# A change to a kernel

A Trainium2 kernel in Tile. Each change is traced through the code before it is run; then its result is given, and at the end why.

## The inputs

From the reference program:

~~~python
D_MODEL = 1024
BATCH = 1
SEQ = 2048
DEPTH = 2
DEC_BATCH = 8
DEC_SEQ = 1
PAST_LEN = 16384
PAGE_SIZE = 128
N_EVEN = (DEPTH + 1) // 2
N_ODD = DEPTH // 2
CONV_CH = D_MODEL // 2
CONV_K = 31
DN_HEAD_DIM = 128
DN_HEADS = (D_MODEL // 2) // DN_HEAD_DIM
DN_WIDTH = DN_HEADS * DN_HEAD_DIM
QKV_CH = 3 * DN_WIDTH
SC_K = 4
DN_CHUNK = 64
EVEN_IN = 3 * CONV_CH + QKV_CH + DN_WIDTH + 2 * DN_HEADS
EVEN_MIX = CONV_CH + DN_WIDTH
EVEN_SPLITS = (CONV_CH, 2 * CONV_CH, 3 * CONV_CH, 3 * CONV_CH + QKV_CH,
               3 * CONV_CH + QKV_CH + DN_WIDTH, 3 * CONV_CH + QKV_CH + DN_WIDTH + DN_HEADS)
POOL_WINDOWS = (2, 4, 8, 16)
POOL_WIDTH = D_MODEL
POOL_GROUP = POOL_WIDTH // len(POOL_WINDOWS)
POOL_BUF = max(POOL_WINDOWS) - 1
N_MEM = 256
XA_HEADS = 4
XA_HEAD_DIM = D_MODEL // XA_HEADS
XA_WIDTH = XA_HEADS * XA_HEAD_DIM
EPS = 1e-6
kernel_name = 'hybrid_conformer_deltanet_pool_decoder_step'
_first_inputs = setup_inputs
_narrow_inputs = setup_inputs
~~~

The reference program's inputs, by name, type and shape:

~~~text
x_prompt: float32 [1, 2048, 1024]
x_sample: float32 [8, 1, 1024]
state_conv_a: float32 [1, 8, 30, 512]
state_qkv_conv: float32 [1, 8, 3, 1536]
state_delta: float32 [1, 8, 4, 128, 128]
state_pool: float32 [1, 8, 15, 1024]
cache_mem_k: float32 [2, 8, 256, 4, 256]
cache_mem_v: float32 [2, 8, 256, 4, 256]
mem_prompt: float32 [1, 256, 1024]
norm_mix: float32 [2, 1024]
norm_xattn: float32 [2, 1024]
norm_final: float32 [1024]
w_in_even: float32 [1, 1024, 3592]
w_out_even: float32 [1, 1024, 1024]
dw_w: float32 [1, 31, 512]
dw_b: float32 [1, 512]
ln_a_g: float32 [1, 512]
ln_a_b: float32 [1, 512]
sc_w: float32 [1, 4, 1536]
a_log: float32 [1, 4]
dt_bias: float32 [1, 4]
dn_norm_g: float32 [1, 128]
w_in_odd: float32 [1, 1024, 2048]
w_pool: float32 [1, 4, 256, 256]
b_pool: float32 [1, 4, 256]
pool_scale: float32 [1, 1024]
w_out_odd: float32 [1, 1024, 1024]
w_xq: float32 [2, 1024, 1024]
w_xk: float32 [2, 1024, 1024]
w_xv: float32 [2, 1024, 1024]
w_xo: float32 [2, 1024, 1024]
~~~

## The kernel

This version passes the check below. Parts that the changes do not touch are left out, as marked.

~~~python
from contextlib import contextmanager
import numpy as np
import concourse.bass as bass
import concourse.tile as tile
from concourse import mybir
F32 = mybir.dt.float32
F32R = mybir.dt.float32r
I32 = mybir.dt.int32
AF = mybir.ActivationFunctionType
ALU = mybir.AluOpType
AX = mybir.AxisListType
PSUM = bass.MemoryType.PSUM
DRAM = bass.MemoryType.DRAM
SEQ = 2048
NS = 8
NT = SEQ + NS
EPS = 1e-6
DT = [(0, 512), (512, 512), (1024, 512), (1536, 260), (1796, 260)]
def fsz(ap):
    n = 1
    for s in ap.shape[1:]:
        n *= s
    return n
class Pool:
    def __init__(self, F, p, bufs, base):
        self.F, self.p, self.bufs, self.hist, self.base = F, p, bufs, {}, base
        self.names = []
    def tile(self, shape, dtype, tag=None, name=None, bufs=None):
        kw = {}
        if tag is not None:
            kw["tag"] = tag
        if bufs is not None:
            kw["bufs"] = bufs
        h = self.hist.setdefault(tag or name, [])
        if len(h) >= (bufs or self.bufs):
            self.F.flush(h[0])
        t = self.p.tile(shape, dtype, name=name, **kw)
        self.names.append(t.tensor.name)
        self.F.slot[t.tensor.name] = self.base
        h.append(t.tensor.name)
        if len(h) > (bufs or self.bufs):
            self.F.slot[t.tensor.name] = self.F.last.get(h.pop(0), self.base)
        return t
class Flow:
    LIM = (1500.0, 3500.0, 1e9)
    VIS = {"pe": 130.0, "act": 190.0, "dve": 130.0, "pool": 110.0}
    def __init__(self, nc, tc):
        self.nc, self.tc = nc, tc
        self.rel = {}
        self.t = {"pe": 0.0, "act": 0.0, "dve": 0.0, "pool": 0.0, "sync": 0.0, "gpsimd": 0.0, "scalar": 0.0}
        self.hw = self.ring = 0.0
        self.tick, self.cold, self.cols = 0, True, 0.0
        self.cur = self.t0 = 0.0
        self.tasks = []
        self.wr, self.rd, self.last, self.slot = {}, {}, {}, {}
        self.hand = {}
        self.pend = {}
    @contextmanager
    def tile_pool(self, name, bufs, **kw):
        key = kw.get("space")
        with self.tc.tile_pool(name=name, bufs=bufs, **kw) as p:
            q = Pool(self, p, bufs, self.rel.get(key, 0.0))
            yield q
            for n in list(self.pend):
                if n in self.pend and not self.pend[n][0].isdisjoint(q.names):
                    self.flush(n)
        self.rel[key] = max([self.rel.get(key, 0.0)] + [self.last.get(n, 0.0) for n in q.names])
    @staticmethod
    def region(ap):
        a, o = ap.ap, ap.offset
        n = ap.tensor.name
        if ap.space == DRAM or a[0][0] == 0:
            return n, -1, 1, o, o + sum((c - 1) * abs(s) for s, c in a)
        p, f = divmod(o, a[0][0])
        return n, p, p + a[0][1] - 1, f, f + sum((c - 1) * abs(s) for s, c in a[1:])
    @staticmethod
    def hits(lst, r, skip=None):
        _, p0, p1, f0, f1 = r
        t = 0.0
        for q0, q1, g0, g1, tm, e in lst:
            if tm > t and q0 <= p1 and p0 <= q1 and g0 <= f1 and f0 <= g1 and e != skip:
                t = tm
        return t
    def ready(self, ins, outs, eng):
        t = 0.0
        for r in ins:
            t = max(t, self.hits(self.wr.get(r[0], ()), r))
        for r in outs:
            n = r[0]
            if r[1] < 0:
                continue
            t = max(t, self.hits(self.wr.get(n, ()), r, eng if eng == "pe" else None), self.hits(self.rd.get(n, ()), r))
            t = max(t, self.slot.get(n, 0.0))
        return t
    def mark(self, ins, outs, eng, end, seen):
        for r in ins:
            lst = self.rd.setdefault(r[0], [])
            lst.append(r[1:] + (end, eng))
            if len(lst) > 48:
                del lst[:16]
            self.last[r[0]] = max(self.last.get(r[0], 0.0), end)
        for r in outs:
            self.hand.setdefault(r[0], set()).add(eng)
            lst = self.wr.setdefault(r[0], [])
            if len(lst) > 24:
                lst[:] = [x for x in lst if not (r[1] <= x[0] and x[1] <= r[2] and r[3] <= x[2] and x[3] <= r[4])][-40:]
            lst.append(r[1:] + (seen, eng))
            self.last[r[0]] = max(self.last.get(r[0], 0.0), seen)
        self.cur = max(self.cur, seen)
    def _op(self, eng, cost, outs, ins, ins_=None):
        ins = [self.region(x) for x in ins if x is not None and not isinstance(x, (int, float))]
        outs = [self.region(x) for x in outs if x is not None]
        if self.pend:
            for r in outs:
                self.flush(r[0])
            for r in ins:
# ... lines 117 to 154 left out
    def move(self, out, in_, scale=None):
        n = fsz(out)
        if self.t["act"] + n / 1.2 + self.act_cost(in_, 1.0 if scale is None else scale) <= self.t["dve"] + n / 0.96 + 68:
            self.copy(out, in_, scale=1.0 if scale is None else scale)
        elif scale is None:
            self.vcopy(out, in_)
        else:
            self.ts(out, in_, scale, ALU.mult)
    def rows(self, out, in_, f):
        k, n = out.shape[1], out.shape[2]
        if self.t["act"] + k * (n / 1.2 + self.act_cost(in_, f)) <= self.t["dve"] + k * n / 0.96 + 68:
            for h in range(k):
                self.copy(out[:, h, :], in_[:, h, :], scale=f[:, h:h + 1])
        else:
            self.tt(out, in_, f.unsqueeze(2).to_broadcast([128, k, n]), ALU.mult)
    def ve(self, n, w=0.0):
        return "pool" if max(self.t["pool"], self.t0) + n * 2.1 + 160 < max(self.t["dve"], self.t0) + n / 0.96 + 68 + w else "dve"
    def _e(self, eng):
        return self.nc.vector if eng == "dve" else self.nc.gpsimd
    def tt(self, out, a, b, op, eng="dve"):
        self._op(eng, fsz(out) / 0.96 + 68 if eng == "dve" else fsz(out) * 2.1 + 160, [out], [a, b])
        self._e(eng).tensor_tensor(out=out, in0=a, in1=b, op=op)
    def stt(self, out, a, s, b, op0, op1, accum=None, eng="dve", dep=0):
        c = 68 if isinstance(s, float) else 130
        self._op(eng, fsz(out) / 0.96 + c if eng == "dve" else fsz(out) * 2.1 + 160, [out, accum], [a, s, b])
        kw = {} if accum is None else {"accum_out": accum}
        self._e(eng).scalar_tensor_tensor(out=out, in0=a, scalar=s, in1=b, op0=op0, op1=op1, **kw)
    def ts(self, out, a, s1, op0, s2=None, op1=None, eng="dve"):
        c = 68 + sum(62 for s in (s1, s2) if s is not None and not isinstance(s, float))
        r = 0.96 if a.space == PSUM else 1.92
        self._op(eng, fsz(out) / r + c if eng == "dve" else fsz(out) * 1.2 + 100, [out], [a, s1, s2])
        if s2 is None:
            self._e(eng).tensor_scalar(out=out, in0=a, scalar1=s1, scalar2=None, op0=op0)
        else:
            self._e(eng).tensor_scalar(out=out, in0=a, scalar1=s1, scalar2=s2, op0=op0, op1=op1)
    def vcopy(self, out, in_, eng="dve"):
        self._op(eng, fsz(out) / 1.3 + 65, [out], [in_])
        self._e(eng).tensor_copy(out=out, in_=in_)
    def recip(self, out, in_):
        self._op("dve", fsz(out) / 0.96 + 68, [out], [in_])
        self.nc.vector.reciprocal(out=out, in_=in_)
    def red(self, out, in_, op):
        self._op("dve", fsz(in_) / 0.96 + 68, [out], [in_])
        self.nc.vector.tensor_reduce(out=out, in_=in_, axis=AX.X, op=op)
    def select(self, out, in_, **kw):
        self._op("pool", fsz(out) / 0.5 + 100, [out], [in_])
        self.nc.gpsimd.affine_select(out=out, in_=in_, **kw)
    def memset(self, ap, v, eng="pool"):
        self._op(eng, fsz(ap) / 0.96 + 65, [ap], [])
        self._e(eng).memset(ap, v)
    def flush(self, name):
        for n in list(self.pend):
            if n in self.pend and name in self.pend[n][0]:
                for a in self.pend.pop(n)[2]:
                    self._dma(*a)
    def emit(self):
        for n in list(self.pend):
            if n in self.pend and self.pend[n][1] <= self.t["pe"]:
                self.flush(n)
    def dma(self, out, in_, eng="sync"):
        load = in_.space == DRAM or out.space != DRAM
        here, there = (out, in_) if load else (in_, out)
        ni, no = here.tensor.name, there.tensor.name
        if self.pend:
            if load:
                self.flush(ni)
                self.flush(no)
            elif ni in self.pend and self.pend[ni][3]:
                self.flush(ni)
        t = self.ready([self.region(in_)], [self.region(out)], eng)
        if t > self.t["pe"]:
            names, t0, args, _ = self.pend.get(ni, (set(), 0.0, [], load))
            self.pend[ni] = names | {ni, no}, max(t, t0), args + [(out, in_, eng, t)], load
            if load:
                nb = 4
                for _, c in out.ap:
                    nb *= c
                self.cur = max(self.cur, max(t + 1125.0, self.ring) + nb / 360.0 + 900.0)
            else:
                self.cur = max(self.cur, t + 2000.0)
            return
        self._dma(out, in_, eng, t)
    def _dma(self, out, in_, eng, t):
        ri, ro = [self.region(in_)], [self.region(out)]
        if eng == "sync" and out.space == DRAM and self.hand.get(in_.tensor.name) == {"act"}:
            eng = "scalar"
        s = max(self.t[eng], t, self.ready(ri, ro, eng))
        nb = 4
        for _, c in out.ap:
            nb *= c
        if eng == "scalar":
            s = max(s, self.t["act"])
            self.t["act"] = self.t[eng] = g = s + 360
        elif eng == "gpsimd":
            s = max(s, self.t["pool"])
            self.t["pool"] = self.t[eng] = g = s + 1060
        else:
            self.t[eng] = s + 50
            s = max(s, self.hw)
            self.hw = g = s + 475
        x = max(g + 650, self.ring)
        self.ring = x + nb / 360.0
        self.mark(ri, ro, "dma", self.ring, self.ring + 900)
        getattr(self.nc, eng).dma_start(out=out, in_=in_)
    def split(self, hi, lo, src, eng="dve", scale=1.0):
        self.copy(hi, src, scale=scale)
        self.tt(lo, src, hi.bitcast(F32), ALU.subtract, eng=eng)
    def spawn(self, gen, hi=1, front=False):
        item = [gen, 0.0, int(hi), None]
        i = 0
        while i < len(self.tasks) and (self.tasks[i][2] > item[2] or not front and self.tasks[i][2] == item[2]):
            i += 1
        self.tasks.insert(i, item)
    def now(self):
        self.cur = self.t0 = self.t["pe"]
    def _step(self, item):
        self.now()
        try:
            w = next(item[0])
        except StopIteration:
            self.tasks.remove(item)
            return
        item[1] = self.cur
        item[3] = w
    def pump(self):
        moved = True
        while moved:
            moved = False
            if self.pend:
                self.emit()
            for item in self.tasks:
                if item[1] > self.t["pe"] or item[3] is not None and not item[3]():
                    continue
                if max(self.t["act"], self.t["dve"]) - self.t["pe"] > self.LIM[item[2]]:
                    continue
                self._step(item)
                moved = True
                break
    def until(self, cond):
        n = 0
        while not cond():
            self.t["pe"] += 100.0
            n += 1
            assert n < 100000, "nothing makes the condition true"
            yield
    def run(self, dense=None):
        if dense is not None:
            for _ in dense:
                self.pump()
                self.now()
    def drain(self):
        while self.tasks or self.pend:
            if not self.tasks:
                for n in list(self.pend):
                    self.flush(n)
                break
            n = len(self.tasks)
            self.pump()
            if not self.tasks:
                break
            ready = [i[1] for i in self.tasks if i[3] is None or i[3]()]
            assert ready, "side tasks wait on each other"
            t = min(ready)
            self.t["pe"] = max(self.t["pe"] + 50.0, t)
class Res:
    def __init__(self, n):
        self.n = n
    def ok(self):
        return self.n > 0
    def take(self):
        assert self.n > 0
        self.n -= 1
    def give(self):
        self.n += 1
NX = 12
NRAW = 3
NMORE = 2
XGAP, XSTART = 1000.0, 8
def rsqrt(F, pool, y, x, n, tag, eng="dve"):
    t = pool.tile([128, n], F32, tag=tag + "rt", name="rt", bufs=1)
    sh = pool.tile([128, n], I32, tag=tag + "i", name="ri", bufs=1)
    F._op("dve", 71, [sh], [x])
    F.nc.vector.tensor_single_scalar(out=sh, in_=x.bitcast(I32), scalar=1, op=ALU.logical_shift_right)
    F.ts(y.bitcast(I32), sh, -1.0, ALU.mult, float(0x5F3759DF), ALU.add)
    for _ in range(3):
        F.tt(t, y, y, ALU.mult, eng=eng)
        F.stt(t, t, -0.5, x, ALU.mult, ALU.mult, eng=eng)
        F.stt(y, t, 1.5, y, ALU.add, ALU.mult, eng=eng)
def token_rstd(F, C, pool, ppool, acc, n, scale, tag):
    ncn = (n + 127) // 128
    ps = ppool.tile([128, 512], F32, tag="bg", name="ps_ss")
    for c in range(ncn):
        F.mm(ps[:, c * 64:(c + 1) * 64], acc[:, c * 128:(c + 1) * 128], C.ones[:, 0:64])
    x = pool.tile([128, ncn], F32, tag=tag + "x", name="ms")
    F.ts(x, ps[:, 0:ncn * 64].rearrange("p (c o) -> p c o", o=64)[:, :, 0], scale, ALU.mult, EPS, ALU.add)
    r = pool.tile([128, ncn], F32, tag=tag + "r", name="rstd", bufs=5)
    rsqrt(F, pool, r, x, ncn, tag)
    return r
def spread(F, C, pool, ppool, r, n, tag, dg=None):
    ncn = (n + 127) // 128
    if dg is None:
        dg = pool.tile([128, ncn * 128], F32, tag=tag + "dg", name="dg")
    for c in range(ncn):
        F.ts(dg[:, c * 128:(c + 1) * 128], C.ident, r[:, c:c + 1], ALU.mult)
    yield
    ps = ppool.tile([128, 512], F32, tag="bg", name="ps_bc")
    F.mm(ps[:, 0:n], C.ones, dg[:, 0:n])
    return ps
def ceil128(n):
    return (n + 127) // 128 * 128
def mm3_steps(F, out, K, w, x):
    (wh, wl), (xh, xl) = w, x
    i, n = 0, 3 * K
    for a, b in ((wh, xh), (wh, xl), (wl, xh)):
        for k in range(K):
            F.mm(out, a(k), b(k), start=(i == 0), stop=(i == n - 1))
            i += 1
            if i % 4 == 0:
                yield
def wk(t, k=8):
    return t.rearrange("p (k c) -> p k c", k=k)
def split_steps(F, hi, lo, src):
    F.copy(hi, src)
    yield
    F.tt(lo, src, hi.bitcast(F32), ALU.subtract)
    yield
class Ring:
    def __init__(self, F, pool, n, raw, width=1024, lw=512, tag="r"):
        self.F, self.pool, self.n, self.nraw, self.width, self.lw, self.tag = F, pool, n, raw, width, lw, tag
        self.parts = width // lw
        self.src, self.first = [], {}
        self.tiles, self.raw, self.when, self.freed = {}, {}, {}, set()
        self.nl = self.ready = 0
        self.lo = lambda n: "dve"
        self.where, self.prev = [[pool, n]], None
        self.more = None
    def add(self, name, srcs, g=None, eng="sync"):
        self.first[name] = len(self.src)
        self.src += [(s, g, eng) for s in srcs]
    def has(self, name, i):
        i += self.first[name]
        return self.ready > i and self.when.get(i, 0.0) <= self.F.t["pe"]
    def get(self, name, i):
        return self.tiles[self.first[name] + i]
    def free(self, name, i):
        self.tiles.pop(self.first[name] + i)
        self.freed.add(self.first[name] + i)
    def place(self, i):
        i %= self.n
        for p, k in self.where:
            if i < k:
                return p, k
            i -= k
    def can(self, i):
        if i < self.n and self.prev and i < self.prev.n:
            return len(self.prev.src) + i - self.prev.n in self.prev.freed
        return (i < self.n or i - self.n in self.freed) and self.place(i)[0] is not None
    def ahead(self):
        if self.more and self.nl < self.more[2] * self.parts:
            return self.nraw + self.more[1]
        return self.nraw
    def load(self):
        s, g, eng = self.src[self.nl // self.parts]
        h = self.nl % self.parts
        p, n = self.pool, self.nraw
        if self.more and self.nl < self.more[2] * self.parts:
            k = self.nl % (n + self.more[1])
            p, n = (p, n) if k < n else self.more[:2]
        r = p.tile([128, self.lw], F32, tag=self.tag + "raw", name="rraw", bufs=n)
        if len(s.shape) == 3 and self.parts > 1:
            self.F.dma(r, s[h], eng=eng)
        elif len(s.shape) == 3:
            self.F.dma(r.rearrange("p (e c) -> p e c", e=s.shape[0]), s.rearrange("e p c -> p e c"), eng=eng)
        else:
            self.F.dma(r, s[:, self.lw * h:self.lw * h + self.lw], eng=eng)
        self.raw[self.nl] = r, self.F.cur
# ... lines 431 to 433 left out
        F, m = self.F, self.parts
# ... lines 435 to 482 left out
def gates(F, C, cp, tp, bgp, D, st):
    ba = st.ba
    def t(name, shape=(128, 4, 17)):
        return tp.tile(list(shape), F32, name=name)
# ... lines 487 to 490 left out
    F.act(e, bl, AF.Exp, scale=-1.0)
# ... lines 492 to 498 left out
    F.act(e, e, AF.Exp, scale=-1.0)
# ... lines 500 to 514 left out
    pc = bgp.tile([128, 512], F32, tag="bg", name="ps_gc")
# ... lines 516 to 522 left out
    st.done.add("gates")
def phase1(F, C, I, D, st, P, R, mmp, bgp, loaders, mix, hp):
# ... lines 525 to 546 left out
        ps = mmp.tile([128, 512], F32, tag="mm", name="ps_mm")
# ... lines 548 to 552 left out
    with F.tile_pool(name="x1", bufs=1, side="right") as xp:
# ... lines 554 to 587 left out
        def squares():
            for t, (o, n) in enumerate(DT):
                acc = xp.tile([128, ceil128(n)], F32, tag="acc", name="acc")
# ... lines 591 to 603 left out
                sums[t] = token_rstd(F, C, xp, bgp, acc, n, 1.0 / 1024, "n")
                yield
        def norms():
            for t, (o, n) in enumerate(DT):
                yield lambda: t in sums and (t < 4 or "kv" in sums)
                dg = xp.tile([128, 512], F32, tag="dg", name="dg", bufs=1)
                bc = yield from spread(F, C, xp, bgp, sums[t], n, "n", dg)
# ... lines 611 to 672 left out
        def ba2(u, pa):
            yield
            ps = bgp.tile([128, 512], F32, tag="bg", name="ps_ba")
# ... lines 676 to 685 left out
        F.spawn(memory(), 2, front=True)
        F.spawn(loaders, 2, front=True)
# ... lines 688 to 774 left out
        qdone.add((b, t))
    fin = {"z": fin_z, "gate": fin_gate, "val": fin_val, "sg": fin_sg, "qkv": fin_qkv}
    def dense_main():
        i = 2
        for m in main[1:]:
            (kind, b), n = m[0], len(m)
            if kind == "gate" and b > 1:
                yield from F.until(lambda: (b - 2, 1) in cdone)
            for t in range(5):
                for j, (kind, b) in enumerate(m):
                    yield from F.until(lambda: R.has("w", i + j) and (kind != "qkv" or t == 4 or rfree.ok()))
                    yield from group(R.get("w", i + j), t, kind, b)
                    if t == 4:
                        R.free("w", i + j)
                if m is main[-1]:
                    if t:
                        P.close(f"h{t}")
                    st.done.add(f"h{t}")
            i += n
            if (kind, b) == ("z", 3):
                st.done.add("z")
    def tail():
        yield lambda: len(qdone) == 48 and "gates" in st.done
        P.close("b1")
        F.spawn(mix(P("m2", 1, side="right")), 2)
        yield lambda: len(cdone) == 8 and "mix" in st.done
        P.close("m2", "a1")
        st.done.add("tail")
    F.spawn(gates(F, C, None, bp, bgp, D, st), 1)
    F.spawn(tail(), 2)
    F.run(dense_main())
    P.close("so")
    st.done.add("so")
class Pools:
    def __init__(self, F):
        self.F, self.open = F, {}
    def __call__(self, name, bufs, **kw):
        self.open[name] = c = self.F.tile_pool(name=name, bufs=bufs, **kw)
        return c.__enter__()
    def close(self, *names):
        for n in names:
            self.open.pop(n).__exit__(None, None, None)
class Fill:
    def __init__(self, F, P, prev, mmp, I, D, C):
        self.F, self.P, self.mmp, self.D, self.C, self.wp = F, P, mmp, D, C, None
        self.units = [(l, hd, w) for l in range(2) for hd in range(4) for w in range(2)]
        R = self.R = Ring(F, prev.pool, 3, prev.nraw, 1024, 512, prev.tag)
        R.prev = prev
        self.RK = Ring(F, None, 2, 1, 512, 512, "k")
        for l, hd, which in self.units:
            e = slice(2 * hd, 2 * hd + 2)
            self.RK.add((l, hd, which), [(D.mv if which else D.mk)[l][2 * hd:2 * hd + 2]])
            R.add((l, hd, which), [I["w_xo" if which else "w_xqT"][l, e][:, :, 512 * f:512 * f + 512] for f in range(2)])
    def begin(self):
        self.wp = self.P("w2", 2, side="right")
        RK = self.RK
        RK.pool = RK.where[0][0] = self.wp
        yield from RK.loader()
    def run(self):
        F, R, D, C, mmp = self.F, self.R, self.D, self.C, self.mmp
        yield from F.until(lambda: self.wp is not None)
        RK, wp = self.RK, self.wp
        for i, u in enumerate(self.units):
            l, hd, which = u
            yield from F.until(lambda: RK.has(u, 0))
            kh, kl = (x.rearrange("p (e m) -> p e m", e=2) for x in RK.get(u, 0))
            for f in range(2):
                yield from F.until(lambda: R.has(u, f))
                w = R.get(u, f)
                for d2 in range(2):
                    g = wp.tile([128, 512], F32, tag="gv", name="gv", bufs=2)
                    ps = mmp.tile([128, 512], F32, tag="mm", name="ps_mm")
                    yield from F.until(lambda: F.slot.get(ps.tensor.name, 0.0) <= F.t["pe"] + 300.0)
                    if which == 0:
                        for j in range(2):
                            d = 256 * d2 + 128 * j
                            n = 0
                            for a, b in ((0, kh), (0, kl), (1, kh)):
                                for e in range(2):
                                    F.mm(ps[:, 256 * j:256 * j + 256], w[a][:, 512 * e + d:512 * e + d + 128], b[:, e, :],
                                         start=(n == 0), stop=(n == 5))
                                    n += 1
                        yield
                        for j in range(2):
                            db = 2 * d2 + j
                            c = slice(256 * j, 256 * j + 256)
                            F.move(g[:, c], ps[:, c], scale=C.g_x[:, l, 4 * f + db:4 * f + db + 1])
                        F.dma(D.G[l][4 * f + 2 * d2:4 * f + 2 * d2 + 2, :, hd * 256:hd * 256 + 256].rearrange("j p m -> p j m"),
                              g.rearrange("p (j m) -> p j m", j=2))
                    else:
                        n = 0
                        for a, b in ((kh, 0), (kh, 1), (kl, 0)):
                            for e in range(2):
                                F.mm(ps, a[:, e, 128 * d2:128 * d2 + 128], w[b][:, 512 * e:512 * e + 512], start=(n == 0), stop=(n == 5))
                                n += 1
                        yield
                        F.move(g, ps)
                        c = hd * 256 + 128 * d2
                        F.dma(D.VW[l][4 * f:4 * f + 4, :, c:c + 128].rearrange("j p m -> p j m"), g.rearrange("p (j c) -> p j c", j=4))
                    F.now()
                R.free(u, f)
            RK.free(u, 0)
def phase2(F, C, I, D, st, P, fill, hp, mmp, bgp, after):
    cq = sq = dx = lp = None
    left = {}
    def ps4():
        return bgp.tile([128, 4, 128], F32, tag="bg", name="ps_bg")
    def ps8():
        return bgp.tile([128, 8, 64], F32, tag="bg", name="ps_bg")
    def big(tag, bufs):
        return sq.tile([128, 4, 128], F32, tag=tag, name=tag, bufs=bufs)
    def small(tag, first, n, shape=(128, 4, 128)):
        i = left[tag] = left.get(tag, -1) + 1
        return hp.tile(list(shape), F32, tag=f"h{first + i % n}", name=tag, bufs=1)
    hu = {}
    def room(tag, n):
        q, b = (dx, 2) if n % 8 in (4, 5) else (cq, SL - 2)
        if tag == "A":
            return q.tile([128, 2, 4, 128], F32, tag=tag, name=tag, bufs=b // 2)
        return q.tile([128, 4, 128], F32, tag=tag, name=tag, bufs=b)
    SL = 8
    slots, vfree = Res(SL), Res(3)
    nxt = [0]
    done = {"A": set(), "T": set(), "L": set(), "S": {-1}, "N": set(), "P": set(), "U": set()}
    inext = [0]
    NL, NI, NP = 1, 1, 3
    m16 = C.m16
    gate = {n: getattr(st, n).rearrange("p (h c) -> p h c", h=4) for n in ("gc", "egc", "ekd", "gl")}
    qkv = D.qkv.rearrange("(x h) p t -> x p h t", x=3)
    zv = D.z.rearrange("h p t -> p h t")
    class HU:
        pass
    def prep(n):
        yield lambda: nxt[0] == n and cq and (n < 4 or dx) and slots.n >= 2 - n % 2 and (n < SL or n // 2 - (SL+1)//2 in done["T"])
        nxt[0] += 1
        slots.take()
        X = hu[n] = HU()
        X.ia = cq.tile([64, 16, 16], F32, tag="a16", name="a16", bufs=(SL + 1) // 2) if n % 2 == 0 else hu[n - 1].ia
        X.A2 = room("A", n) if n % 2 == 0 else hu[n - 1].A2
        X.A = X.A2[:, n % 2]
        tok = slice(128 * n, 128 * n + 128)
# ... lines 916 to 971 left out
        F.cur = t
# ... lines 973 to 976 left out
        done["A"].add(n)
# ... lines 978 to 991 left out
        done["P"].add(n)
    def inv16(t):
        yield lambda: inext[0] == t and done["A"] >= {2 * t, 2 * t + 1} and (t < 1 + NI or t - 1 - NI in done["U"])
# ... lines 995 to 999 left out
        F.select(out=x, in_=x, pattern=[[1, 16], [-1, 16]], compare_op=ALU.not_equal, fill=1.0, base=0, channel_multiplier=0)
# ... lines 1001 to 1012 left out
        done["T"].add(t)
    def levels(t):
        yield lambda: lp and t in done["T"]
        U = A = hu[2 * t].A2.rearrange("p c h j -> p (c h) j")
# ... lines 1017 to 1021 left out
        done["U"].add(t)
# ... lines 1023 to 1026 left out
        ps = ps8()
# ... lines 1028 to 1035 left out
        ps = ps8()
# ... lines 1037 to 1041 left out
        ps = ps8()
# ... lines 1043 to 1058 left out
        ps = ps8()
# ... lines 1060 to 1076 left out
        ps = ps8()
# ... lines 1078 to 1082 left out
        done["L"] |= {2 * t, 2 * t + 1}
# ... lines 1084 to 1088 left out
    def scan():
        yield lambda: sq
        S = [sq.tile([128, 128], F32, name=f"S{h}") for h in range(4)]
# ... lines 1092 to 1094 left out
        for n in range(16):
            yield lambda: n in done["L"]
# ... lines 1097 to 1109 left out
            for h in range(4):
                F.mm(pv[:, h, :], X.A[:, h, :], x[:, h, :])
            vn = big("vn", 1)
            F.copy(vn, pv)
            yield ofree.ok
            ofree.take()
            pd, po = ps4(), ps4()
            for h in range(4):
                F.mm(pd[:, h, :], X.kd[:, h, :], vn[:, h, :])
            for h in range(4):
                F.stt(S[h], S[h], gate["gl"][:, h, n:n + 1], pd[:, h, :], ALU.mult, ALU.add)
            for h in range(4):
                F.mm(po[:, h, :], X.qk[:, h, :], vn[:, h, :])
            o = big("o", 3)
            F.tt(o, po, qs, ALU.add)
            if n + 2 < 16:
                qn.append(load_q(n + 2))
                F.now()
            yield
            oq[n] = o, X.ss
            done["S"].add(n)
            slots.give()
            hu.pop(n)
        for h in range(4):
            F.dma(D.o_delta_p[h], S[h])
    def onorms(i):
        for n in range(i, 16, 2):
            yield lambda: n in oq
            o, ss = oq.pop(n)
            z = sq.tile([128, 4, 128], F32, tag=f"z{i}", name="z", bufs=1)
            F.dma(z, zv[:, :, 128 * n:128 * n + 128])
            F.now()
            os = sq.tile([128, 4], F32, tag=f"os{i}", name="os", bufs=1)
            for h in range(4):
                j = sq.tile([128, 128], F32, tag="junkq", name="junkq", bufs=1)
                F.act(j, o[:, h, :], AF.Square, accum=os[:, h:h + 1])
            yield
            F.ts(ss[:, 0:4], ss[:, 0:4], EPS, ALU.add, EPS * 128, ALU.mult)
            F.stt(os, os, 1.0 / 128, ss[:, 0:4], ALU.mult, ALU.add)
            f = sq.tile([128, 4], F32, tag=f"of{i}", name="of", bufs=1)
            rsqrt(F, sq, f, os, 4, f"o{i}")
            yield
            F.rows(o, o, f)
            yield
            pt = ps4()
            for h in range(4):
                F.tr(pt[:, h, :], o[:, h, :], C.ident)
            F.stt(z, pt, C.dng[:, 0:1], z, ALU.mult, ALU.mult)
            F.dma(D.b[n // 2].rearrange("h p t -> p h t")[:, :, 128 * (n % 2):128 * (n % 2) + 128], z)
            ofree.give()
            done["N"].add(n)
            yield
    def every(f, first, step, last=16):
        for n in range(first, last, step):
            yield from f(n)
    fill.R.lo = fill.RK.lo = lambda n: F.ve(n, 2500.0)
    F.spawn(scan(), 2)
    for i in range(NL):
        F.spawn(every(levels, i, NL, 8), 2)
    for i in range(NI):
        F.spawn(every(inv16, i, NI, 8), 2)
    for i in range(2):
        F.spawn(onorms(i), 1)
    for i in range(NP):
        F.spawn(every(prep, i, NP), 2)
    def places():
        nonlocal cq, sq, dx, lp
        yield lambda: st.done >= {"h1", "tail"}
        cq = P("d2", 1, side="right")
        yield lambda: "h2" in st.done
        sq = P("s2", 1, side="right")
        F.spawn(fill.begin(), 2, front=True)
        yield lambda: "h3" in st.done
        lp = P("l2", 1, side="right")
        yield lambda: st.done >= {"h4", "so"}
        dx = P("d3", 1, side="right")
        yield lambda: len(done["P"]) == 16 and len(done["U"]) == 8
        P.close("h0")
        after.begin(mmp, bgp, done["N"])
        after.R.where[1][0] = P("ring", 1)
        yield lambda: len(done["L"]) == 16 and 13 in done["S"] and "fill" in st.done
        P.close("d3", "l2", "w2")
        after.W.p2 = P("work2", 1)
    def late():
        P.close("bg2", "mm2", "s2", "d2", "const1")
    def run():
        F.LIM = (1500.0, 3800.0, 1000000000.0)
        F.run(fill.run())
        st.done.add("fill")
        F.run(F.until(lambda: after.W is not None and after.W.p2 is not None))
        F.LIM = (2000.0, 6000.0, 1e9)
        after.go(lambda: len(done["N"]) == 16, late)
    F.spawn(places(), 2)
    return run
NG = 8
def gn(g):
    return 264 if g == 0 else 256
def load_cols(F, dst, src, g, eng="sync"):
    F.dma(dst[:, :, 0:256], src[:, :, 256 * g:256 * g + 256], eng=eng)
    if g == 0:
        F.dma(dst[:, :, 256:264], src[:, :, SEQ:NT], eng=eng)
def kt(v):
    return v.rearrange("p k t -> p t k")
class Work:
    def __init__(self, F, p, mmp, bgp):
        self.F, self.p, self.mmp, self.bgp = F, p, mmp, bgp
        self.p2 = self.sp = self.tpp = None
        self.xbuf, self.mbuf, self.sq = Res(1), Res(1), Res(1)
    def pair(self, w, n):
        return tuple(self.p2.tile([128, 8, n], F32R, tag=w + s, name=w + s, bufs=1) for s in "hl")
    def t(self, tag, shape, bufs=1):
        return (self.p2 if tag in ("y0", "y1") else self.p).tile(shape, F32, tag=tag, name="w_" + tag, bufs=bufs)
    def ps(self):
        return self.mmp.tile([128, 512], F32, tag="mm", name="ps_mm")
def square_sum(F, W, x, n, acc=None, last=True, eng="pool"):
    new = acc is None
    if new:
        acc = W.t("sqb", [128, 2, n])
    for q in range(x.shape[1] // 2):
        v = x[:, 2 * q:2 * q + 2, 0:n]
        if new and q == 0:
            F.act(acc, v, AF.Square)
        else:
            sq = W.t("sqq", [128, 2, n])
            F.act(sq, v, AF.Square)
            F.tt(acc, acc, sq, ALU.add, eng=eng)
    if not last:
        return acc
    npad = ceil128(n)
    a = W.t("sqa", [128, npad])
    if npad > n:
        F.memset(a[:, n:npad], 0.0)
    F.tt(a[:, 0:n], acc[:, 0], acc[:, 1], ALU.add, eng=eng)
    return a
def tok_rstd(F, C, W, acc, n, scale):
    return token_rstd(F, C, W.p, W.bgp, acc, n, scale, "w")
def tok_spread(F, C, W, r, n):
    return spread(F, C, W.p, W.bgp, r, n, "w", dg=W.t("sqq", [128, ceil128(n)]))
def mm3(F, R, W, name, j, x, n):
    yield from F.until(lambda: R.has(name, j))
    w = [wk(t) for t in R.get(name, j)]
    ps = W.ps()
    yield from mm3_steps(F, ps[:, 0:n], 8, (lambda k: w[0][:, k, :], lambda k: w[1][:, k, :]),
                         (lambda k: x[0][:, k, :], lambda k: x[1][:, k, :]))
    return ps
SLACK = 1000
def e2(F, C, W, I, D, st, R, bdone, over, grow, spawn):
    ready = {}
    cv, sv = (x.rearrange("b p t -> p b t") for x in (D.c, D.sg))
    xv = I["xT"].rearrange("(k p) t -> p k t", p=128)
    ln, used = {}, set()
    def norm():
        for g in range(NG):
            n = gn(g)
            yield lambda: g < 2 or g - 2 in used
            c = W.t("cd"[g % 2], [128, 4, n])
            load_cols(F, c, cv, g)
            yield
            cs = W.t("sqa", [128, n])
            F.red(cs, kt(c), ALU.add)
            yield
            ps = W.bgp.tile([128, 512], F32, tag="bg", name="ps_mean")
            F.mm(ps[:, 0:n], C.ones, cs)
            F.stt(c, ps[:, 0:n].unsqueeze(1).to_broadcast([128, 4, n]), -1.0 / 512, c, ALU.mult, ALU.add)
            yield
            acc = square_sum(F, W, c, n)
            yield
            r = tok_rstd(F, C, W, acc, n, 1.0 / 512)
            yield
            ps = yield from tok_spread(F, C, W, r, n)
            F.tt(c, c, ps[:, 0:n].unsqueeze(1).to_broadcast([128, 4, n]), ALU.mult)
            yield
            for q in range(4):
                F.act(c[:, q, :], c[:, q, :], AF.Silu, scale=C.lng[:, q:q + 1], bias=C.lnb[:, q:q + 1])
            ln[g] = c
    def prep():
        for g in range(NG):
            n = gn(g)
            sg = W.t("f", [128, 4, n])
            load_cols(F, sg, sv, g)
            yield lambda: g in ln
            c = ln.pop(g)
            F.tt(c, c, sg, ALU.mult)
            yield lambda: bdone >= {2 * g, 2 * g + 1}
            b = W.t("f", [128, 4, n])
            F.dma(b, D.b[g].rearrange("b p t -> p b t"))
            tb = F.cur
            F.now()
            res = W.xbuf if g % 2 == 0 else W.mbuf
            yield lambda: W.p2 is not None and res.ok()
            res.take()
            m = W.pair("x" if g % 2 == 0 else "m", n)
            yield from split_steps(F, m[0][:, 0:4], m[1][:, 0:4], c)
            used.add(g)
            yield lambda: F.t["pe"] >= tb
            yield from split_steps(F, m[0][:, 4:8], m[1][:, 4:8], b)
            ready[g] = m, res
    def load_x(g, h):
        xr = W.t(f"y{h}", [128, 4, gn(g)])
        load_cols(F, xr, xv[:, 4 * h:4 * h + 4], g)
        return xr
    def dense():
        xr = {(0, h): load_x(0, h) for h in range(2)}
        grown = False
        def wait(cond):
            nonlocal grown
            yield from F.until(lambda: cond() or not grown and over())
            if not grown and over():
                grow()
                grown = True
                yield from F.until(cond)
        for g in range(NG):
# ... lines 1322 to 1341 left out
            st.done.add(("x", 0, g))
# ... lines 1343 to 1347 left out
def attn(F, C, W, D, st, R, l, xin, xout):
# ... lines 1349 to 1352 left out
    def prep():
        for g in range(NG):
            acc, ch = None, []
            yield lambda: ("x", l, g) in st.done
# ... lines 1357 to 1375 left out
    def softmax(i, hf, sc, r16):
# ... lines 1377 to 1384 left out
        P = Ps[i]
# ... lines 1386 to 1397 left out
        ps = W.tpp.tile([128, 4, 128], F32, tag="tp", name="ps_pt")
# ... lines 1399 to 1443 left out
    def dense_pv(g):
# ... lines 1445 to 1464 left out
        st.done.add(("x", "o", g))
# ... lines 1466 to 1478 left out
        ps = yield from tok_spread(F, C, W, r, 256)
# ... lines 1480 to 1505 left out
def odd_u(F, C, W, I, D, st, R, rr):
    ready, rdone = {}, {}
    S = NSP()
    S.udone = S.pdone = S.zdone = -1
    def prep():
        for g in range(NG):
            n = gn(g)
            yield lambda: ("x", "o", g) in st.done and (g > 0 or "s0" in st.done)
# ... lines 1514 to 1585 left out
    def dense_z(v):
# ... lines 1587 to 1590 left out
        yield from F.until(lambda: R.has("wp", 1))
        for j in range(2):
            ps = W.ps()
            c = slice(256 * gi + 128 * j, 256 * gi + 128 * j + 128)
            wh = [R.get("wp", k)[0][:, c] for k in range(2)]
            wl = [R.get("wp", k)[1][:, c] for k in range(2)]
# ... lines 1597 to 1636 left out
    def end():
        yield from dense_z(4 * NG - 2)
        yield from dense_z(4 * NG - 1)
        for k in range(2):
            R.free("wp", k)
        F.dma(D.o_pool_p, S.halo)
        F.dma(D.o_pool_u, S.us)
        st.done.add("ou")
    return prep(), dense(), end
def odd_g(F, C, W, D, st, R, rr, before, spawn):
# ... lines 1647 to 1665 left out
    def dense():
# ... lines 1667 to 1705 left out
        for g in range(NG):
# ... lines 1707 to 1753 left out
            st.done.add(("x", 1, g))
# ... lines 1755 to 1761 left out
def colsum(F, C, bgp, x, n):
    ps = bgp.tile([128, 512], F32, tag="bg", name="ps_cs")
    F.mm(ps[:, 0:n], C.ones, x)
    return ps[:, 0:n]
def sample_mix(F, C, p, bgp, I, D, st):
    def t(shape, name):
        return p.tile(shape, F32, name="m_" + name, bufs=1)
    def sig(out, x, name):
        F.act(out, x, AF.Exp, scale=-1.0)
        F.ts(out, out, 1.0, ALU.add)
        F.recip(out, out)
    def t2(shape, tag, bufs=1):
# ... lines 1774 to 1782 left out
    def load(i):
        S = t2([128, 512], "S", 3)
# ... lines 1785 to 1795 left out
        cs, F.cur = nxt.pop(0)
# ... lines 1797 to 1807 left out
        qs, F.cur = nxt.pop(0)
# ... lines 1809 to 1824 left out
    ps = colsum(F, C, bgp, sq, 64)
# ... lines 1826 to 1832 left out
    dg = t([8, 2, 4, 8], "dg")
# ... lines 1834 to 1836 left out
    F.tt(dg[:, 0], id8, st.beta[0:8, :, 16].unsqueeze(2).to_broadcast([8, 4, 8]), ALU.mult)
    F.tt(dg[:, 1], id8, eg8.unsqueeze(2).to_broadcast([8, 4, 8]), ALU.mult)
    yield
    ps = bgp.tile([128, 512], F32, tag="bg", name="ps_be")
    F.mm(ps[:, 0:64], C.ones[0:8, :], dg.rearrange("p a b c -> p (a b c)"))
# ... lines 1842 to 1847 left out
    ps = colsum(F, C, bgp, kd, 32)
# ... lines 1849 to 1851 left out
    def loads():
        for e in range(8):
            yield free.ok
            free.take()
            S = t2([128, 512], "S", 3).rearrange("p (a b) -> p a b", a=4)
# ... lines 1857 to 1860 left out
    def steps(i):
        for e in range(i, 8, 2):
# ... lines 1863 to 1869 left out
            ps = bgp.tile([128, 512], F32, tag="bg", name="ps_ks")
# ... lines 1871 to 1882 left out
            ps = bgp.tile([128, 512], F32, tag="bg", name="ps_vb")
# ... lines 1884 to 1895 left out
    yield lambda: "z" in st.done
# ... lines 1897 to 1899 left out
    ps = colsum(F, C, bgp, kd, 32)
# ... lines 1901 to 1906 left out
    st.done.add("mix")
def sample_attn(F, C, W, I, D, st, l):
    E = "gpsimd"
    p, bgp = W.sp, W.bgp
    def t(shape, name, bufs=1):
        return p.tile(shape, F32, name="a_" + name, tag="a_" + name, bufs=bufs)
# ... lines 1913 to 1919 left out
    ps = colsum(F, C, bgp, s8, 8)
# ... lines 1921 to 1927 left out
    def rows(x, w, hi):
# ... lines 1929 to 1939 left out
        for hf in range(2):
            acc = t([16, 512], "acc")
            for k in range(8):
# ... lines 1943 to 1952 left out
                ps = bgp.tile([128, 512], F32, tag="bg", name="ps_row")
# ... lines 1954 to 1962 left out
        return W.p.tile([128, 512], F32R, tag=tag, name="a_" + tag, bufs=1)
# ... lines 1964 to 1997 left out
    ps = bgp.tile([128, 512], F32, tag="bg", name="ps_sct")
# ... lines 1999 to 2003 left out
    P = t([32, 512], "acc")[:, 0:256]
# ... lines 2005 to 2008 left out
    F.dma(D.sp[l], P, eng=E)
# ... lines 2010 to 2025 left out
    if l:
        yield lambda: ("x", 1, 7) in st.done
    for x in rows(oT, I["w_xo"][l], place("rb")):
# ... lines 2029 to 2033 left out
        ps = bgp.tile([128, 512], F32, tag="bg", name="ps_ot")
        for j in range(4):
            F.tr(ps[:, 16 * j:16 * j + 16], acc[:, 128 * j:128 * j + 128], C.ident[0:16, 0:16])
        ps = ps[:, 0:64].rearrange("p (a b) -> p a b", a=4)
# ... lines 2038 to 2040 left out
    if l == 0:
        F.dma(D.x2[0][:, :, 256:264], st.xs, eng=E)
        st.done.add("s0")
# ... lines 2044 to 2047 left out
    ps = colsum(F, C, bgp, s8, 8)
# ... lines 2049 to 2052 left out
    F.dma(D.o_y_s, hs, eng=E)
    st.done.add("s1")
# ... lines 2055 to 2058 left out
    C = NS_()
    C.ones = cp.tile([128, 128], F32, name="ones")
    F.memset(C.ones, 1.0)
    z = p1.tile([128, 128], F32, name="zeros")
    C.zeros = z
    F.memset(z, 0.0)
    C.ident = cp.tile([128, 128], F32, name="ident")
    F.select(out=C.ident, in_=z, pattern=[[-1, 128]], compare_op=ALU.not_equal, fill=1.0, base=0, channel_multiplier=1)
    C.sel16 = p1.tile([16, 64], F32, name="sel16")
    F.select(out=C.sel16, in_=z[0:16, 0:64], pattern=[[-1, 64]], compare_op=ALU.not_equal, fill=1.0, base=0, channel_multiplier=1)
    F.select(out=C.sel16, in_=C.sel16, pattern=[[-1, 64]], compare_op=ALU.not_equal, fill=1.0, base=-8, channel_multiplier=1)
# ... lines 2070 to 2073 left out
    C.g_mix = vec("g_mix", [128, 2, 8], I["norm_mix"], cp)
    C.dww = vec("dww", [128, 4, 31], I["dw_w"])
    C.dwb = vec("dwb", [128, 4], I["dw_b"])
    C.scw = vec("scw", [128, 12, 4], I["sc_w"])
    F.ts(C.dww, C.dww, 0.5, ALU.mult)
    C.tri = p1.tile([128, 128], F32, name="tri")
    dn = p1.tile([128, 3], F32, name="dn")
    C.dng, C.m16 = dn[:, 0:1], dn[:, 1:3]
    F.dma(C.dng, I["dn_g"])
    e8 = C.tri[:, 0:8]
    F.select(out=e8, in_=C.ones[:, 0:8], pattern=[[-16, 8]], compare_op=ALU.is_ge, fill=0.0, base=0, channel_multiplier=1)
    F.select(out=e8, in_=e8, pattern=[[16, 8]], compare_op=ALU.is_ge, fill=0.0, base=15, channel_multiplier=-1)
    F.red(C.m16, e8.rearrange("p (b s) -> p s b", s=2), ALU.add)
    F.select(out=C.tri, in_=C.ones, pattern=[[1, 128]], compare_op=ALU.is_ge, fill=0.0, base=0, channel_multiplier=-1)
    C.negm = C.zeros
    F.select(out=C.negm, in_=C.zeros, pattern=[[-1, 128]], compare_op=ALU.is_ge, fill=-1e30, base=0, channel_multiplier=1)
    C.dtb = vec("dtb", [128, 4], I["dt_bias"].to_broadcast([128, 4]))
    C.alog = vec("alog", [128, 4], I["a_log"].to_broadcast([128, 4]))
# ... lines 2092 to 2097 left out
    C.g_x = vec("g_x", [128, 2, 8], I["norm_xattn"])
    C.lng = vec("lng", [128, 4], I["ln_a_g"])
    C.lnb = vec("lnb", [128, 4], I["ln_a_b"])
    C.psc = vec("psc", [128, 8], I["pool_scale"])
    C.pbs = vec("pbs", [128, 8], I["b_pool"])
    F.tt(C.pbs, C.pbs, C.psc, ALU.mult)
    C.g_fin = vec("g_fin", [128, 8], I["norm_final"])
NR = 1
class Rest:
    def __init__(self, F, C, P, I, D, st):
        self.F, self.C, self.P, self.I, self.D, self.st, self.W = F, C, P, I, D, st, None
    def ring(self, prev):
        C, D, I = self.C, self.D, self.I
# ... lines 2111 to 2116 left out
        R.add("wp", [I["w_pool"][k] for k in range(2)])
# ... lines 2118 to 2122 left out
    def begin(self, mmp, bgp, bdone):
        F, C, D, I, st, R = self.F, self.C, self.D, self.I, self.st, self.R
        wp = self.P("work", 1)
        W = self.W = Work(F, wp, mmp, bgp)
        rr = wp.tile([128, NG, 3], F32, name="rr")
# ... lines 2128 to 2136 left out
    def go(self, over, close):
        F = self.F
        self.over, self.close = over, close
        F.run(chain(*[d for p, d in self.parts]))
        F.drain()
        self.P.close("wbg", "wtp", "wmm", "smp", "ring2", "work2", "ring", "work", "wf")
    def grow(self):
        P, W = self.P, self.W
        self.close()
        W.mmp, W.tpp, W.bgp = P("wmm", 5, space=PSUM), P("wtp", 1, space=PSUM), P("wbg", 2, space=PSUM)
        W.sp = P("smp", 1, side="right")
        self.R.where[2][0] = P("ring2", 1)
def build(nc, tc, I, O):
    F = Flow(nc, tc)
    D = NS_()
    with F.tile_pool(name="dr", bufs=1, space=DRAM) as dr, F.tile_pool(name="const", bufs=1) as cp, tc.manual_schedule():
        st = NS_()
# ... lines 2154 to 2180 left out
        C = consts(F, tc, I, cp, p1)
        st.ba = p1.tile([128, 17, 8], F32, name="st_ba")
        st.ps = p1.tile([128, 8, 8], F32, name="st_ps")
        st.pq = p1.tile([128, 12, 8], F32, name="st_pq")
        st.beta, st.g = p1.tile([128, 4, 17], F32, name="beta"), p1.tile([128, 4, 17], F32, name="g")
# ... lines 2186 to 2188 left out
        st.xs = cp.tile([128, 8, 8], F32, name="st_xs")
        st.done = set()
        consts2(F, C, I, cp)
        P = Pools(F)
        P.open["const1"] = p12
        fp, mmp, bgp = P("wf", 1), P("mm2", 3, space=PSUM), P("bg2", 5, space=PSUM)
# ... lines 2195 to 2198 left out
        delta = phase2(F, C, I, D, st, P, fill, hp, mmp, bgp, rest)
        phase1(F, C, I, D, st, P, R, mmp, bgp, chain(R.loader(), fill.R.loader(), rest.ring(fill.R)),
               lambda p: sample_mix(F, C, p, bgp, I, D, st), hp)
# ... lines 2202 to 2269 left out
~~~

## The check

Each version is built for the chip and then run in the instruction-level simulator with its race detector on. The run must end, and the outputs must be finite and agree with the reference within bounds. A version can fail by a data race, a semaphore race, a deadlock, NaN or inf, wrong values, a read of memory that it has not written, or a refusal by the build. The simulator fills memory that was never written with NaN and refuses most reads of bytes that still belong to an earlier tile. Tile gives a tile its slot at its first write; tiles of one tag take their slots in the order in which the code first writes them, while other ready work may be reordered; a deadlock over slots is found when the kernel is built.

## Change 1, to the kernel above

~~~diff
--- before.py
+++ after.py
@@ -43,6 +43,7 @@
         return t
 class Flow:
     LIM = (1500.0, 3500.0, 1e9)
+    LATE = 2000.0
     VIS = {"pe": 130.0, "act": 190.0, "dve": 130.0, "pool": 110.0}
     def __init__(self, nc, tc):
         self.nc, self.tc = nc, tc
@@ -222,6 +223,7 @@
             elif ni in self.pend and self.pend[ni][3]:
                 self.flush(ni)
         t = self.ready([self.region(in_)], [self.region(out)], eng)
+        t = t + self.LATE if t else t
         if t > self.t["pe"]:
             names, t0, args, _ = self.pend.get(ni, (set(), 0.0, [], load))
             self.pend[ni] = names | {ni, no}, max(t, t0), args + [(out, in_, eng, t)], load
~~~

### Trace

1. The diff, hunk by hunk.
   - Hunk 1 adds a class constant `LATE = 2000.0` to `Flow`. It touches no buffer, tag or shape.
   - Hunk 2, in `Flow.dma`, replaces a nonzero `t` by `t + 2000.0`. That moves the time at which a DMA leaves `pend`, and the `t` kept for `_dma`. It touches every DMA with a modelled dependency, but no operand, size, bank or semaphore.

2. The new name resolves: `self.LATE` finds the class attribute. `ready` starts from `t = 0.0` and takes maxima, so `t` is a number. A zero `t` stays zero and goes straight to `_dma`; 5000 with pe at 6000 was immediate and now enters `pend` at 7000. More DMAs are therefore emitted later in program order.

3. Can a compute instruction read a tile before its delayed load is emitted? Take `onorms`: `F.dma(z, zv[...])`, then `F.stt(z, pt, ..., z, ...)`. `_op` runs `for r in outs: self.flush(r[0])`, and z is both output and input, so the load is emitted first. For tiles that are inputs only, the loop `for r in ins:` begins, but its body is left out. Baseline loads with `t > pe` already used that path, and the change adds no new kind of entry to it.

4. Can compute overwrite a tile whose store is pending? In `Fill.run`, `gv` has 2 buffers. The third `gv` tile finds `len(h) >= 2`, so `self.F.flush(h[0])` emits the first tile's store before the new tile exists. The fourth does the same with the second. Writing again into the same tile reaches the flush over `outs`. `F.move` goes through `_op` by `copy`, `vcopy` or `ts`. This closes.

5. Can a load from DRAM pass a delayed store? `onorms` stores to `D.b[n // 2]` and adds n to `done["N"]`; `prep` in `e2` loads `D.b[g]` once both numbers are in. The load calls `flush(no)`, where `no` is the DRAM tensor's name, and each pending store's set holds `{ni, no}`. All such stores are emitted before `ready` is evaluated. The same holds for `D.G`, `D.VW` and `st.xs` into `D.x2[0]`.

6. The converse: a store does not flush a pending load from the same DRAM tensor. Is any DRAM range read and later rewritten? The printed stores to `D.b`, `D.G`, `D.VW` and `D.x2[0]` each fill their own range by n, unit or columns. No printed overwrite follows a read; the rest are left out.

7. Two loads into one tile: `load_cols` with g = 0 issues columns 0:256 and then 256:264. The second load's `flush(ni)` emits the first, so no piece is lost. Several stores from one tile append to `args`, and `flush` emits all in order.

8. Could slots deadlock? A new tile's load may enter the sync queue only after its predecessor's pending store, or the load would block that store. Creation flushes `h[0]` first, as in step 4. For `f` with one buffer, the `sg` load is flushed by `F.tt(c, c, sg, ...)` before `b` is created. If a load with `t = 0` overtakes an older delayed load of its tag, both are within `bufs`, and the older is flushed when its place is needed.

9. Pools that close: on exit `tile_pool` flushes every entry whose names meet `q.names`, before the inner Tile pool exits. `drain` can break with entries in `pend` once tasks are empty, but `go` then closes "smp", "work2" and the others, which emits stores such as `o_y_s`. Final output is not lost there.

10. Can the builder's clock stall? `_dma` takes `s = max(self.t[eng], t, ...)`, so an early flush pushes sync, act or pool up to about 2000 ns ahead. `pump` may hold hi = 0 or 1 tasks, yet `until` adds 100 per turn and `drain` at least 50. The assertion at 100000 turns allows 10 ms. `tb` in `prep` rises by about 2000 and is reached by the same advance.

11. The shifted clocks alter choices in `move`, `rows` and `ve`. `move` and `rows` choose act or dve, both legal on PSUM. `ve` may choose pool; the Trainium skill says GpSimd cannot access PSUM. Its printed use is `R.lo`, whose call is left out. In `split`, the two subtract operands are `src` and `hi`; no printed line passes a PSUM `src` with pool.

12. Weighing: the change only moves emission points, and reads, rewrites, slot reuse and closing each force the pending DMA out. The riskiest access is a load of freshly stored DRAM, closed by `self.flush(no)`. What remains is a left-out DRAM rewrite or an unusual queue order. The forecast is a pass, probably with different timing.

Verdict before the run: it passes the check (chance of passing: 83 in 100).

### Result

The version was refused by the build.

~~~text
AssertionError: assertion failed: !self.released
  line 275, in _step: w = next(item[0])
  line 1281, in norm: ps = yield from tok_spread(F, C, W, r, n)
  line 362, in spread: ps = ppool.tile([128, 512], F32, tag="bg", name="ps_bc")
  line 37, in tile: t = self.p.tile(shape, dtype, name=name, **kw)
~~~

## Trying a fix

The assertion `!self.released` says that a tile was asked of a closed pool: in the side task `norm`, line 362 of `spread` makes `ps_bc` in `ppool`. `tok_spread` binds `W.bgp` as an argument; `spread` then writes `dg` and yields before its tile() call. While `norm` is suspended there, `wait` in `dense` can see `over()` and call `grow`, whose `late` closes "bg2" and which then sets `W.bgp` to "wbg". The resumed generator still holds "bg2". The `LATE` line shifts the modelled times, so `grow` now falls into that yield. The repair must read `W.bgp` after the yield. Passing `W` and resolving the pool in `spread` mends every `tok_spread` call and leaves phase 1's open pool as it is. The printed `ps_mean` and `W.ps()` already look their pools up at use.

~~~diff
--- before.py
+++ after.py
@@ -360,5 +360,5 @@
         F.ts(dg[:, c * 128:(c + 1) * 128], C.ident, r[:, c:c + 1], ALU.mult)
     yield
-    ps = ppool.tile([128, 512], F32, tag="bg", name="ps_bc")
+    ps = getattr(ppool, "bgp", ppool).tile([128, 512], F32, tag="bg", name="ps_bc")
     F.mm(ps[:, 0:n], C.ones, dg[:, 0:n])
     return ps
@@ -1247,5 +1247,5 @@
     return token_rstd(F, C, W.p, W.bgp, acc, n, scale, "w")
 def tok_spread(F, C, W, r, n):
-    return spread(F, C, W.p, W.bgp, r, n, "w", dg=W.t("sqq", [128, ceil128(n)]))
+    return spread(F, C, W.p, W, r, n, "w", dg=W.t("sqq", [128, ceil128(n)]))
 def mm3(F, R, W, name, j, x, n):
     yield from F.until(lambda: R.has(name, j))
~~~

After the yield the tile comes from whichever pool `W.bgp` names: "bg2" before `grow`, "wbg" after it. No yield lies between that tile() call, the matmul and the caller's printed `F.tt`. `Pool` has no `bgp`, so phase 1 is unchanged. PSUM stays at 5 + 1 + 2 banks and no tile is added. The remaining risk is another order fault in left-out lines, such as reuse of `sqq` or a second stale pool, exposed by the shifted clock. Chance of passing: 77 in 100.

The patched version passed the check.

The run confirms the reading made before the patch: with `LATE` kept, reading `W.bgp` after the `yield` lets the build and the simulator finish; the patched version was not run on a chip. The patch cures the fault for the check and gives up no part of the change and no overlap, since it adds no wait. The run does not test each possible position of `grow` among the tasks. The lines that hand `grow` to `e2` and those in which its `dense` calls `wait` are left out, so that this `grow` is `Rest.grow` is read from the names and from the closed pool in the message.

## Why change 1 failed

The rule comes from the message together with the code: a pool that has been closed gives no tile, so a generator that can be suspended while its pool is closed and replaced has to look the pool up after its last `yield` before the allocation. Before the change the same lines stood in `spread` and `tok_spread`; only the schedule protected them, because `grow` did not run while `norm` was suspended in that gap. `LATE` also raises `F.cur`, which sets when a task resumes.

On a chip. The build refuses this version, so no program exists and nothing reaches a chip.

The trace in hindsight. Step 9 is true as far as it goes, but too narrow. It asked only whether pending DMAs survive a close, and never whether a suspended generator still holds the closed pool. No step visited `spread`, `tok_spread` or `grow`, although all three are printed and show the gap.

Step 12's "only moves emission points" is false, and so is its forecast of a pass; its list of what remains names no closed pool. In `dma` the larger `t` enters `self.cur`, and `_step` copies that into `item[1]`, which decides when `pump` resumes a task. Step 10 saw this for `tb` and step 11 for engine choice, yet neither carried it to task order against `grow`.

To carry over. When a change shifts the modelled times that resume generator tasks, check each generator that takes a pool as an argument, or keeps one in a local name, and yields before allocating from it, against every place that closes or replaces that pool.
